# A change to a kernel

A Trainium2 kernel in raw Bass. Each change is traced through the code before it is run; then its result is given, and at the end why.

## The inputs

From the reference program:

~~~python
D_MODEL = 1024
BATCH = 1
SEQ = 2048
DEPTH = 1
HEAD_DIM = 64
CONV_HEADS = 6
CONV_DIM = CONV_HEADS * HEAD_DIM
FOURIER_HEADS = 4
FOURIER_DIM = FOURIER_HEADS * HEAD_DIM
POOL_WINDOWS = (2, 4, 8, 16)
POOL_GROUPS = len(POOL_WINDOWS)
POOL_GROUP_DIM = 96
POOL_DIM = POOL_GROUPS * POOL_GROUP_DIM
MIX_DIM = CONV_DIM + FOURIER_DIM + POOL_DIM
IN_PROJ_DIM = 3 * CONV_DIM + FOURIER_DIM + POOL_DIM
CONV_WIDTH = 3
D_FF = ((8 * D_MODEL // 3 + 255) // 256) * 256
EPS = 1e-6
kernel_name = "hybrid_conv_fourier_pool_encoder"
_drawn_inputs = setup_inputs
def setup_inputs(seed: int = 0) -> dict:
    key = jax.random.key(seed)
    ks = jax.random.split(key, 16)
    f32 = jnp.float32
    nrm = lambda k, shape, fan: jax.random.normal(k, shape, f32) * (fan ** -0.5)
    return {
        "x": jax.random.normal(ks[0], (BATCH, SEQ, D_MODEL), f32),
        "g_mix": 1.0 + 0.02 * jax.random.normal(ks[1], (DEPTH, D_MODEL), f32),
        "w_in": nrm(ks[2], (DEPTH, D_MODEL, IN_PROJ_DIM), D_MODEL),
        "w_conv": nrm(ks[3], (DEPTH, CONV_WIDTH, CONV_DIM), CONV_WIDTH),
        "w_fourier": nrm(ks[4], (DEPTH, FOURIER_HEADS, HEAD_DIM, HEAD_DIM), HEAD_DIM),
        "w_pool": nrm(ks[5], (DEPTH, POOL_GROUPS, POOL_GROUP_DIM, POOL_GROUP_DIM), POOL_GROUP_DIM),
        "pool_scale": 1.0 + 0.02 * jax.random.normal(ks[6], (DEPTH, POOL_DIM), f32),
        "w_out": nrm(ks[7], (DEPTH, MIX_DIM, D_MODEL), MIX_DIM),
        "g_ffn": 1.0 + 0.02 * jax.random.normal(ks[8], (DEPTH, D_MODEL), f32),
        "w1": nrm(ks[9], (DEPTH, D_MODEL, D_FF), D_MODEL),
        "w3": nrm(ks[10], (DEPTH, D_MODEL, D_FF), D_MODEL),
        "w2": nrm(ks[11], (DEPTH, D_FF, D_MODEL), D_FF),
        "g_final": 1.0 + 0.02 * jax.random.normal(ks[12], (D_MODEL,), f32),
    }
def setup_inputs(seed=0):
    import zlib
    import numpy as np
    out = dict(_drawn_inputs(seed))
    spreads = {}
    factors = {'g_mix': 2.682, 'pool_scale': 19.852, 'g_ffn': 20.891, 'g_final': 24.031}
    for name, (base, spread) in spreads.items():
        noise = np.random.default_rng([zlib.crc32(name.encode()), seed]).standard_normal(out[name].shape)
        drawn = base * np.exp(spread * noise) if base else spread * noise
        out[name] = __import__('jax').numpy.asarray(drawn.astype(out[name].dtype))
    for name, factor in factors.items():
        out[name] = (out[name] * factor).astype(out[name].dtype)
    return out
~~~

## The kernel

This version passes the check below. Parts that the changes do not touch are left out, as marked.

~~~python
import concourse.bass as bass
from concourse import mybir
from contextlib import ExitStack
P = 128
S = 2048
D = 1024
KT = D // P
NB = S // 512
CT = 3
FT = 2
CONV = CT * P
FOUR = FT * P
# ... lines 13 to 15 left out
TILES = S // P
R1 = 16
EPS = 1e-6
PAD = 8
# ... lines 20 to 23 left out
class Alloc:
# ... lines 25 to 31 left out
    def sem(self, name):
        return self.stack.enter_context(self.nc.semaphore(name))
    def block(self):
        return self.stack.enter_context(self.nc.Block())
def mm3(nc, out, terms):
    last = len(terms) - 1
    for n, ((a_hi, a_lo), (b_hi, b_lo)) in enumerate(terms):
        nc.tensor.matmul(out, a_hi, b_hi, start=(n == 0), stop=False)
        nc.tensor.matmul(out, a_hi, b_lo, start=False, stop=False)
        ins = nc.tensor.matmul(out, a_lo, b_hi, start=False, stop=(n == last))
    return ins
def split_lo(nc, out, whole, hi):
    return nc.vector.tensor_tensor(out, whole, hi.bitcast(F32), ALU.subtract)
def place(nc, start, *tensors):
    with ExitStack() as stack:
        if start:
            stack.enter_context(nc.sbuf_tensor(f"below_{tensors[0][0]}", [P, start // 4], F32))
        return [stack.enter_context(nc.sbuf_tensor(name, shape, *(dt or [F32])))
                for name, shape, *dt in tensors]
def pair(name, shape):
    return (name + "_hi", shape, F32R), (name + "_lo", shape, F32R)
K = 1024
HALF_K = K // 2
AT_SMALL = 0
AT_R0 = 3 * HALF_K
AT_R1 = AT_R0 + 32 * K
AT_UF = AT_R1 + 32 * K
# ... lines 59 to 64 left out
AT_WP = AT_CONV + 59 * (K // 4)
# ... lines 66 to 72 left out
def stage_ab(nc, t, m, block, ident, ps, uf):
    BT = 4
    NT = 14
    LASTB = NB - 1
    TILES_Z = NT * NB
    HALO = 2 * PAD
    PW = HALO + 512 + PAD
    OW = 512 + PAD
# ... lines 81 to 84 left out
    NCH = FT * MB // CH
    F3_TILES = {10: range(0, 4), 11: range(4, 8), 12: range(8, 12), 13: range(12, 16)}
    CUTS_F = (0, 2, 3, 4, 5, 7, 8)
    CUTS_3 = (0, 2, 4, 6, 8)
    x_v = t["x"].rearrange("o (n p) d -> (o n) p d", p=P)
    w_v = t["w_in"].rearrange("o (k p) c -> p (o k) c", p=P)
# ... lines 91 to 101 stand in the diff
    wp_hi, wp_lo = place(nc, AT_WP, *pair("wp", [P, CT, CT * P]))
    (yp,) = place(nc, AT_YP, ("yp", [P, CT, OW]))
    wp_raw, dft, wf = place(nc, AT_G3, ("wp_raw", [P, CT, CT * P]), ("dft", [P, 2, P]), ("wf", [P, FT, P]))
    m_hi, m_lo, us_hi, us_lo, tw_raw, tw_hi, tw_lo, ab_hi, ab_lo, g = place(
        nc, AT_R0, *pair("m", [P, FT, 3 * P]), *pair("us", [P, 2, FT, P]), ("tw_raw", [P, 2, 2, P]),
        *pair("tw", [P, 2, 2, P]), *pair("ab", [P, 2, FT, 3 * P]), ("g", [P, 2, 2, FT, P]))
    (g3,) = place(nc, AT_X, ("g3", [P, MB, FT, P]))
    g3_hi, g3_lo, t16, t16_hi, t16_lo = place(
        nc, AT_G3, *pair("g3s", [P, 2, CH, P]), ("t16", [P, 64]), *pair("t16", [P, 64]))
# ... lines 111 to 117 stand in the diff
    g3_ld = [m.sem(f"a_g3_ld{i}") for i in range(4)]
    cy_st, py_st = m.sem("a_cy_st"), m.sem("a_py_st")
    zeroed, init = m.sem("a_zeroed"), m.sem("a_init")
    consts_set, sq_done, ms_done, rstd_done, xn_done, tr_done, xhi_done, xlo_done = (
        m.sem(f"a_{n}") for n in ("consts", "sq", "ms", "rstd", "xn", "tr", "xhi", "xlo"))
    whi_done, wlo_done = m.sem("a_whi"), m.sem("a_wlo")
    z_mm = m.sem("a_z_mm")
    act_ev, dve_ev = m.sem("a_act_ev"), m.sem("a_dve_ev")
    tap0, tap1, tap2, conv_done, carried = (m.sem(f"a_{n}") for n in ("tap0", "tap1", "tap2", "conv", "carried"))
    pstep, pool_done = m.sem("a_pstep"), m.sem("a_pool")
    wph, wpl, prh, prl, p_mm, p_ev = (m.sem(f"a_{n}") for n in ("wph", "wpl", "prh", "prl", "p_mm", "p_ev"))
    mix_mm, mhi, mlo = m.sem("f_mix_mm"), m.sem("f_mhi"), m.sem("f_mlo")
# ... lines 130 to 135 stand in the diff
        if h_tile(G):
            return dve_ev, sum(h_tile(x) for x in range(G + 1))
        return act_ev, sum(not h_tile(x) for x in range(G + 1))
    def w_dest(G):
        if G < TILES_Z:
            return w_hi[:, G % 3, :, :], w_lo[:, G % 3, :, :]
        e, j = divmod(G - TILES_Z, 4)
        return tuple(x[:, 2 * j:2 * j + 2, :] for x in wo[e])
    def w_src(G):
        raw = w_raw[:, G % 3, :, :]
        return raw if G < TILES_Z else raw.rearrange("p a b -> p (a b)").rearrange("p (k d) -> p k d", k=2)
    def w_free(engine, G):
        if G < TILES_Z:
            if G >= 3:
                engine.wait_ge(z_mm, G - 2)
        elif G == TILES_Z:
# ... lines 152 to 155 left out
        elif G == TILES_Z + 4:
            engine.wait_ge(z_mm, TILES_Z)
    def next_tile(b, k):
        return BT * (b + 1) + (k - 2) // 3 if b < LASTB and k in (2, 5, 8, 11) else None
    def steps_of(b, k):
        return [STEPS * (k - F_TILES[0]) + j for j in range(STEPS)] if b == LASTB and k in F_TILES else []
    def chunks_of(b, k):
        return F3_TILES.get(k, ()) if b == LASTB else ()
    pieces = [(j, r // P, r % P, r - 96 * j, n) for j in range(4)
              for r, n in ([(0, 96)], [(96, 32), (128, 64)], [(192, 64), (256, 32)], [(288, 96)])[j]]
    NC = 5 + 2 * FT + len(pieces)
    def w_load(sp, G):
        if G >= 3:
            sp.wait_ge(wlo_done, G - 2)
        if G < TILES_Z:
            k = G % NT
            col = 3 * CONV + k * P
            if k >= 5:
                q, r = divmod(k - 5, 3)
                col = (CONV, 2 * CONV, 0)[r] + q * P
            src = w_v[:, :, col:col + P]
        else:
            e, j = divmod(G - TILES_Z, 4)
            rows = (slice(0, 2), slice(2, 6, 3), slice(6, 8), slice(3, 5))[j]
            src = wo_v[:, rows, e * 512:(e + 1) * 512]
        sp.dma_start(w_src(G), src).then_inc(w_ld[G % 3], 16)
    def w_split_hi(act, G):
        act.wait_ge(w_ld[G % 3], 16 * (G // 3 + 1))
        w_free(act, G)
        nc.scalar.activation(w_dest(G)[0], w_src(G), ACT.Copy).then_inc(whi_done, 1)
    def w_split_lo(dve, G):
        dve.wait_ge(whi_done, G + 1)
        split_lo(nc, w_dest(G)[1], w_src(G), w_dest(G)[0]).then_inc(wlo_done, 1)
    def evac(act, G, dst):
        act.wait_ge(z_mm, G + 1)
        nc.scalar.activation(dst, ps[:, 4 + G % 3, :], ACT.Copy).then_inc(act_ev, 1)
    def conv_of(G):
        b, k = divmod(G, NT)
        q = (k - 5) // 3
        return b, q, CT * b + q, 513 if b == LASTB else 512
    def conv_first(act, G):
        b, q, n, W = conv_of(G)
        act.wait_ge(dve_ev, n + 1)
        nc.scalar.activation(X[:, 0:W], ub[:, q, 0:W], ACT.Copy, scale=wconv[:, q, 0:1]).then_inc(tap0, 1)
        if b:
            act.wait_ge(carried, n - CT + 1)
        evac(act, G, bb[:, q, 1:513])
    def conv_rest(dve, G):
# ... lines 204 to 206 left out
        nc.vector.scalar_tensor_tensor(out=X[:, 0:W], in0=ub[:, q, 1:1 + W], scalar=wconv[:, q, 1:2],
                                       in1=X[:, 0:W], op0=ALU.mult, op1=ALU.add).then_inc(tap1, 1)
        dve.wait_ge(tap1, n + 1)
        nc.vector.scalar_tensor_tensor(out=X[:, 0:W], in0=ub[:, q, 2:2 + W], scalar=wconv[:, q, 2:3],
                                       in1=X[:, 0:W], op0=ALU.mult, op1=ALU.add).then_inc(tap2, 1)
        dve.wait_ge(tap2, n + 1)
        dve.wait_ge(act_ev, evacuated(G)[1])
        nc.vector.tensor_tensor(X[:, 0:W], X[:, 0:W], bb[:, q, 0:W], ALU.mult).then_inc(conv_done, 1)
        if b < LASTB:
            dve.wait_ge(conv_done, n + 1)
            nc.vector.tensor_copy(ub[:, q, 0:2], ub[:, q, 512:514])
            nc.vector.tensor_copy(bb[:, q, 0:1], bb[:, q, 512:513]).then_inc(carried, 1)
    def conv_store(sp, G):
        b, q, n, W = conv_of(G)
        sp.wait_ge(conv_done, n + 1)
        c0 = 1 if b == 0 else 0
        t0 = 512 * b - 1
        sp.dma_start(t["yd"][:, q, t0 + c0:t0 + W], X[:, c0:W]).then_inc(cy_st, 16)
# ... lines 225 to 239 stand in the diff
        for dst, src in ((wconv[:, :, :], "wconv"), (invw[:, :], "invw"), (invcnt[:, :, :], "invcnt"),
                         (pscale[:, :], "pscale"), (dft[:, :, :], "dft64")):
            sp.dma_start(dst, t[src]).then_inc(c_ld, 16)
        sp.wait_ge(zeroed, 1)
        for h in range(2 * FT):
            lane = slice(64 * (h % 2), 64 * (h % 2) + 64)
            sp.dma_start(wf[lane, h // 2, lane], t["w_fourier"][0, h, :, :]).then_inc(c_ld, 16)
        for j, tile, p0, r0, n in pieces:
            sp.dma_start(wp_raw[p0:p0 + n, tile, 96 * j:96 * j + 96], t["w_pool"][0, j, r0:r0 + n, :]
                         ).then_inc(c_ld, 16)
        x_load(4)
        def tw_load(n):
            if n >= 2:
                sp.wait_ge(twl, n - 1)
# ... lines 254 to 262 stand in the diff
                    x_load(n)
            if b == LASTB and k == 1:
                sp.wait_ge(z_mm, NT * LASTB)
                tw_load(0)
                tw_load(1)
            for s in steps_of(b, k):
# ... lines 269 to 275 left out
            if b == LASTB and k == 8:
# ... lines 277 to 279 left out
                sp.wait_ge(wpl, 1)
                sp.wait_ge(mix_mm, 1)
                sp.dma_start(t16[:, :], t["t16"]).then_inc(t16_ld, 16)
                for i in range(4):
                    for a in range(4):
                        b0 = i * MB // 4
                        k2 = slice(32 * a + b0, 32 * a + b0 + MB // 4)
# ... lines 287 to 289 left out
            if k == 9:
                sp.wait_ge(p_ev, CT * (b + 1) + (b == LASTB))
                c0, c1 = (PAD if b == 0 else 0), (OW if b == LASTB else 512)
                t0 = 512 * b - PAD
                sp.dma_start(t["yd"][:, CT:2 * CT, t0 + c0:t0 + c1], yp[:, :, c0:c1]).then_inc(py_st, 16)
            if k >= 5 and (k - 5) % 3 == 2:
                if G < TILES_Z - 1:
                    conv_store(sp, G)
    @block.gpsimd
    def _(pool):
        nc.gpsimd.memset(consts[:, 0:1], -0.5)
# ... lines 301 to 322 stand in the diff
            if j == 0 and b >= 2:
# ... lines 324 to 330 stand in the diff
            if n >= 2:
                act.wait_ge(f1_mm, n - 1)
            nc.scalar.activation(us_hi[:, n % 2, :, :], uf_v[:, n, :, :], ACT.Copy).then_inc(ush, 1)
        def step(s):
            if s < R1:
# ... lines 336 to 338 left out
                for c in range(FT):
                    ins = nc.scalar.activation(ab_hi[:, s % 2, c, :], ps[:, 2 * (s % 2) + c, 0:3 * P],
                                               ACT.Copy)
                ins.then_inc(abh, 1)
# ... lines 343 to 345 left out
                nc.scalar.activation(tw_hi[:, s % 2, :, :], tw_raw[:, s % 2, :, :], ACT.Copy).then_inc(twh, 1)
            if s >= 2:
# ... lines 348 to 351 left out
                nc.scalar.activation(g[:, n % 2, :, :, :], ps[:, 7, :].rearrange(
                    "p (c i x) -> p i c x", c=FT, i=2), ACT.Copy).then_inc(g_ev, 1)
        def f3_split(c):
            if c == 0:
                act.wait_ge(t16_ld, 16)
                nc.scalar.activation(t16_hi[:, :], t16[:, :], ACT.Copy).then_inc(t16h, 1)
# ... lines 358 to 361 left out
            nc.scalar.activation(g3_hi[:, c % 2, :, :], g3[:, j * CH:(j + 1) * CH, ct, :], ACT.Copy
                                 ).then_inc(g3h, 1)
        def f3_evac(c):
            j, ct = divmod(c, FT)
            act.wait_ge(f3_mm, c + 1)
            out = uf[:, ct, :].rearrange("p (m b) -> p b m", b=MB)[:, j * CH:(j + 1) * CH, :]
            nc.scalar.activation(out, ps[:, c % 4, 0:64 * CH].rearrange("p (b m) -> p b m", b=CH), ACT.Copy
# ... lines 369 to 390 stand in the diff
                act.wait_ge(mix_mm, 1)
                for c in range(FT):
                    nc.scalar.activation(m_hi[:, c, P:3 * P], ps[:, c, 0:2 * P], ACT.Copy)
                    ins = nc.scalar.activation(m_hi[:, c, 0:P], ps[:, c, P:2 * P], ACT.Copy, scale=-1.0)
                ins.then_inc(mhi, 1)
# ... lines 396 to 401 left out
            if k < 2:
                evac(act, G, uf[:, k, b * 512:(b + 1) * 512])
                if b == LASTB and k == 1:
# ... lines 405 to 407 left out
            elif k < 5:
                i = k - 2
                act.wait_ge(init, 1)
                if b:
                    act.wait_ge(pool_done, CT * (b - 1) + i + 1)
                evac(act, G, pb[:, i, HALO:HALO + 512])
            else:
# ... lines 415 to 420 left out
                elif r == 2:
                    if G < TILES_Z - 1:
                        conv_first(act, G)
            if k == 5 + (b == LASTB):
# ... lines 425 to 427 left out
                w = OW if b == LASTB else 512
                nc.scalar.activation(pr_hi[:, :, 0:w], pooled[:, :, 0:w], ACT.Copy).then_inc(prh, 1)
            if k in (8, 9):
                if k == 8 and b:
                    act.wait_ge(py_st, 16 * b)
                for o in ((0, 1), (2,))[k - 8]:
                    act.wait_ge(p_mm, CT * b + o + 1)
                    nc.scalar.activation(yp[:, o, 0:512], ps[:, 2 + o % 2, :], ACT.Copy,
                                         scale=pscale[:, o:o + 1]).then_inc(p_ev, 1)
                if b == LASTB and k == 9:
                    act.wait_ge(p_mm, CT * NB + 1)
                    for o in range(CT):
                        ins = nc.scalar.activation(yp[:, o, 512:OW], ps[:, 7, o * PAD:(o + 1) * PAD], ACT.Copy,
                                                   scale=pscale[:, o:o + 1])
                    ins.then_inc(p_ev, 1)
            if b < LASTB and k in (0, 2, 5, 8):
                square(BT * (b + 1) + (k + 1) // 3)
            if b == LASTB and k == 9:
                f3_split(0)
                f3_split(1)
    @block.vector
    def _(dve):
# ... lines 450 to 464 stand in the diff
        def chain(ins):
            steps[0] += 1
            ins.then_inc(pstep, 1)
            dve.wait_ge(pstep, steps[0])
        def window_sums(i, b):
            E = PW if b == LASTB else PW - PAD
            U, A, B = pb[:, i, :], sums[:, 0, :], sums[:, 1, :]
# ... lines 472 to 488 left out
        def window_means(i, b, parts):
            E = PW if b == LASTB else PW - PAD
            U = pb[:, i, :]
            for p0, p1, w in parts:
                chain(nc.vector.scalar_tensor_tensor(
                    out=pooled[p0:p1, i, 0:E - 2 * PAD], in0=w[p0:p1, PAD:E - PAD],
                    scalar=invw[p0:p1, i:i + 1], in1=U[p0:p1, PAD:E - PAD], op0=ALU.mult,
                    op1=ALU.subtract))
                if b in (0, LASTB):
                    e, c0 = (0, HALO) if b == 0 else (1, HALO + 512 - PAD)
                    ed = edge[p0:p1, e * PAD:(e + 1) * PAD]
                    chain(nc.vector.tensor_tensor(ed, w[p0:p1, c0:c0 + PAD],
                                                  invcnt[p0:p1, i, e * PAD:(e + 1) * PAD], ALU.mult))
                    chain(nc.vector.tensor_tensor(pooled[p0:p1, i, c0 - PAD:c0], ed, U[p0:p1, c0:c0 + PAD],
                                                  ALU.subtract))
            nc.vector.tensor_copy(U[:, 0:HALO], U[:, 512:512 + HALO]).then_inc(pool_done, 1)
        def step(s):
            if s < R1:
                dve.wait_ge(abh, s + 1)
                for c in range(FT):
                    ins = split_lo(nc, ab_lo[:, s % 2, c, :], ps[:, 2 * (s % 2) + c, 0:3 * P],
                                   ab_hi[:, s % 2, c, :])
                ins.then_inc(abl, 1)
# ... lines 512 to 514 left out
                split_lo(nc, tw_lo[:, s % 2, :, :], tw_raw[:, s % 2, :, :], tw_hi[:, s % 2, :, :]
                         ).then_inc(twl, 1)
        def us(n):
            dve.wait_ge(ush, n + 1)
            split_lo(nc, us_lo[:, n % 2, :, :], uf_v[:, n, :, :], us_hi[:, n % 2, :, :]).then_inc(usl, 1)
        def f3_split(c):
            j, ct = divmod(c, FT)
            if c == 0:
                dve.wait_ge(t16h, 1)
                split_lo(nc, t16_lo[:, :], t16[:, :], t16_hi[:, :]).then_inc(t16l, 1)
            dve.wait_ge(g3h, c + 1)
            split_lo(nc, g3_lo[:, c % 2, :, :], g3[:, j * CH:(j + 1) * CH, ct, :], g3_hi[:, c % 2, :, :]
# ... lines 527 to 553 stand in the diff
                x_lo(n)
            if b == LASTB and k == 0:
                dve.wait_ge(mhi, 1)
                for c in range(FT):
                    split_lo(nc, m_lo[:, c, P:3 * P], ps[:, c, 0:2 * P], m_hi[:, c, P:3 * P])
                    ins = nc.vector.scalar_tensor_tensor(out=m_lo[:, c, 0:P], in0=ps[:, c, P:2 * P],
                                                         scalar=-1.0, in1=m_hi[:, c, 0:P].bitcast(F32),
                                                         op0=ALU.mult, op1=ALU.subtract)
                ins.then_inc(mlo, 1)
            for j, s in enumerate(steps_of(b, k)):
# ... lines 564 to 566 left out
                elif k in (3, 4, 5) and j == 1:
# ... lines 568 to 571 left out
            if b == LASTB and k == 1:
                us(0)
                us(1)
            if 2 <= k < 5:
# ... lines 576 to 578 left out
                if b < LASTB:
                    window_means(k - 2, b, window_sums(k - 2, b))
            elif k >= 5:
                q, r = divmod(k - 5, 3)
                n = CT * b + q
                if r == 1:
# ... lines 585 to 588 left out
                    nc.vector.tensor_tensor(ub[:, q, 2:514], ps[:, 4 + G % 3, :], X[:, 0:512], ALU.mult
                                            ).then_inc(dve_ev, 1)
                elif r == 2:
                    if G < TILES_Z - 1:
                        conv_rest(dve, G)
            if k == 6 + (b == LASTB):
                dve.wait_ge(prh, b + 1)
                w = OW if b == LASTB else 512
                split_lo(nc, pr_lo[:, :, 0:w], pooled[:, :, 0:w], pr_hi[:, :, 0:w]).then_inc(prl, 1)
            if b == LASTB and k == 9:
                f3_split(0)
                f3_split(1)
    @block.tensor
# ... lines 602 to 612 stand in the diff
                pe.wait_ge(wlo_done, G + 1)
                if G >= 3:
                    pe.wait_ge(*evacuated(G - 3))
            xb = xT[G // NT % 2]
            for c in range(c0, c1):
                a, x = (w_hi[:, G % 3, c, :], w_lo[:, G % 3, c, :]), (xb[0][:, c, :], xb[1][:, c, :])
                out = ps[:, 4 + G % 3, :]
                nc.tensor.matmul(out, a[0], x[0], start=(c == 0), stop=False)
                nc.tensor.matmul(out, a[0], x[1], start=False, stop=False)
                ins = nc.tensor.matmul(out, a[1], x[0], start=False, stop=(c == KT - 1))
            if c1 == KT:
                ins.then_inc(z_mm, 1)
        def f1(n):
            pe.wait_ge(usl, n + 1)
            if n == 0:
                pe.wait_ge(mlo, 1)
                pe.wait_ge(p_ev, CT * LASTB)
            if n >= 2:
                pe.wait_ge(abl, n - 1)
            for c in range(FT):
                ins = mm3(nc, ps[:, 2 * (n % 2) + c, 0:3 * P],
                          [((us_hi[:, n % 2, c, :], us_lo[:, n % 2, c, :]), (m_hi[:, c, :], m_lo[:, c, :]))])
            ins.then_inc(f1_mm, 1)
        def f2(n):
# ... lines 637 to 644 left out
            mm3(nc, ps[:, 7, :].rearrange("p (c x) -> p c x", c=FT), terms).then_inc(f2_mm, 1)
        def f3(c):
# ... lines 647 to 649 left out
            for b in range(CH):
                ins = mm3(nc, ps[:, c % 4, b * 64:(b + 1) * 64],
                          [((g3_hi[:, c % 2, b, :], g3_lo[:, c % 2, b, :]), (t16_hi[:, :], t16_lo[:, :]))])
            ins.then_inc(f3_mm, 1)
        def pool_mix(b, o, out, c0, c1):
            tiles = ((0, 1), (0, 1, 2), (1, 2))[o]
            return mm3(nc, out, [((wp_hi[:, i, o * P:(o + 1) * P], wp_lo[:, i, o * P:(o + 1) * P]),
                                  (pr_hi[:, i, c0:c1], pr_lo[:, i, c0:c1])) for i in tiles])
        pe.wait_ge(x_c_ld, 32)
        for n in range(BT):
            transposes(n)
        for G in range(TILES_Z):
            b, k = divmod(G, NT)
            if (n := next_tile(b, k)) is not None:
                transposes(n)
            if k == 0:
                pe.wait_ge(xlo_done, BT * (b + 1))
            if b == LASTB and k == 0:
                pe.wait_ge(c_ld, 16 * NC)
                for c in range(FT):
                    for f in range(2):
                        ins = nc.tensor.matmul(ps[:, c, f * P:(f + 1) * P], dft[:, f, :], wf[:, c, :],
                                               start=True, stop=True)
                ins.then_inc(mix_mm, 1)
# ... lines 674 to 681 left out
            elif chunks_of(b, k):
# ... lines 683 to 690 left out
            if k in (8, 9):
                pe.wait_ge(prl, b + 1)
                pe.wait_ge(wpl, 1)
                for o in ((0, 1), (2,))[k - 8]:
                    if CT * b + o >= 2:
                        pe.wait_ge(p_ev, CT * b + o - 1 if o == 2 else CT * b)
                    if b == LASTB:
                        pe.wait_ge(abl, R1)
                    pool_mix(b, o, ps[:, 2 + o % 2, :], 0, 512).then_inc(p_mm, 1)
                if b == LASTB and k == 9:
                    pe.wait_ge(g_ev, R1)
                    for o in range(CT):
                        ins = pool_mix(b, o, ps[:, 7, o * PAD:(o + 1) * PAD], 512, OW)
                    ins.then_inc(p_mm, 1)
    return dict(wo=wo, wlo=wlo_done, z_mm=z_mm, p_mm=p_mm, g3l=g3l, f3_mm=f3_mm, f3_ev=f3_ev, cy_st=cy_st,
                py_st=py_st, act_ev=act_ev, dve_ev=dve_ev, n_wlo=(TILES_Z + 4, TILES_Z + 8), n_z=TILES_Z,
                n_p=CT * NB + 1, n_f3=NCH, n_act_ev=sum(not h_tile(x) for x in range(TILES_Z)),
                n_dve_ev=sum(h_tile(x) for x in range(TILES_Z)), last=TILES_Z - 1,
                chunks=range(TILES_Z + 4, TILES_Z + 8), w_load=w_load, w_split_hi=w_split_hi,
                w_split_lo=w_split_lo, conv_first=conv_first, conv_rest=conv_rest, conv_store=conv_store)
def stage_cd(nc, t, m, block, ident, ps, uf, ab):
    x_v = t["x"].rearrange("o (n p) d -> (o n) p d", p=P)
# ... lines 713 to 715 left out
    HT = TILES // 2
    FW = GF * P
    XC = KT // 2
# ... lines 719 to 721 left out
    consts, ss, rstd = place(nc, AT_SMALL + 1024, ("cconsts", [P, 2]), ("css", [P, 2]), ("crstd", [P, 2]))
    (raw,) = place(nc, AT_RAW, ("raw", [P, 2, D]))
    (w13_raw,) = place(nc, AT_W13, ("w13_raw", [P, 2, KT, FW]))
    wo = ab["wo"]
    ys_hi, ys_lo, x_in, xm, xn, xt, g_b = place(
# ... lines 727 to 734 left out
    sil, hf, gf_b, junk = place(
        nc, AT_RAW + 8 * K, ("sil", [P, GF, 512]), ("hf", [P, GF, 512]), ("gf_b", [P, D]),
        ("junk", [P, D], mybir.dt.bfloat16))
    g_ld = m.sem("c_g_ld")
    yr_ld = [m.sem(f"c_yr_ld{i}") for i in range(2)]
    x_ld = [m.sem(f"c_x_ld{i}") for i in range(2)]
# ... lines 741 to 747 left out
    sq_done = m.sem("c_sq_done")
# ... lines 749 to 783 left out
    def _(sp):
# ... lines 785 to 788 left out
        def x_load(n, s):
            if later(n):
                sp.wait_ge(xm_done, 2 * n - 2)
            sp.dma_start(x_in[:, s, :], x_v[bass.ds(n, 1), :, :].rearrange("o p d -> p (o d)")
                         ).then_inc(x_ld[s], 16)
# ... lines 794 to 805 left out
        def load_xf(part, b, k):
            c = (2 * part + b) * XC + k
            if c >= 2:
                sp.wait_ge(xfl, c - 1)
            sp.dma_start(raw[:, c % 2, :].rearrange("p (k t) -> p k t", k=2),
                         t["xt"][:, 2 * k:2 * k + 2, (2 * part + b) * 512:(2 * part + b + 1) * 512]
                         ).then_inc(xf_ld[c % 2], 16)
        def load_acc(part, b):
            n0 = part * HT + 4 * b
            sp.dma_start(acc[:, 4 * b:4 * b + 4, :], xm_v[n0:n0 + 4, :, :].rearrange("n p d -> p n d")
                         ).then_inc(acc_ld[part][b], 16)
        def store_out(part, b):
            for n in range(part * HT + 4 * b, part * HT + 4 * b + 4):
                sp.wait_ge(o_done, n + 1)
                sp.dma_start(t["out"][0, n * P:(n + 1) * P, :], acc[:, n % HT, :]).then_inc(o_st[part][b], 16)
# ... lines 821 to 825 left out
        ab["w_load"](sp, ab["chunks"][0])
        ab["w_load"](sp, ab["chunks"][1])
        sp.wait_ge(ab["z_mm"], ab["n_z"])
        x_load(0, 0)
        ab["w_load"](sp, ab["chunks"][2])
        ab["w_load"](sp, ab["chunks"][3])
        x_load(1, 1)
        sp.wait_ge(ab["g3l"], ab["n_f3"])
        sp.dma_start(g_b[:, :], t["g_ffn"].to_broadcast([P, D])).then_inc(g_ld, 16)
# ... lines 835 to 839 left out
        def tile(n, s, more=True):
            if more:
                yr_load(n + 3, (s + 1) % 2)
            store(n, s)
            x_load(n + 2, s)
        tile(0, 0)
        tile(1, 1)
        load13(0)
        with sp.Fori(1, HT // 2) as i:
# ... lines 849 to 864 stand in the diff
        sp.wait_ge(tr_done, TILES)
        for s in range(2):
            sp.wait_ge(xm_st[s], 16 * HT)
            sp.wait_ge(xt_st[s], 16 * HT)
        load2(0)
        for b in range(2):
            load_acc(0, b)
        sp.dma_start(gf_b[:, :], t["g_final"].to_broadcast([P, D])).then_inc(gf_ld, 16)
# ... lines 873 to 881 left out
        for k in range(XC):
            load_xf(1, 0, k)
        sp.wait_ge(w2l, GROUPS)
        load2(0)
        for k in range(XC):
            load_xf(1, 1, k)
# ... lines 888 to 904 left out
    def _(pool):
        nc.gpsimd.memset(consts[:, 0:1], -0.5)
        nc.gpsimd.memset(consts[:, 1:2], EPS).then_inc(consts_set, 1)
        pool.wait_ge(consts_set, 1)
        def rms(n, s, squares, mean, root):
            pool.wait_ge(squares, n + 1)
            nc.gpsimd.tensor_tensor(ss[:, s:s + 1], ss[:, s:s + 1], consts[:, 1:2], ALU.add
                                    ).then_inc(mean, 1)
            pool.wait_ge(mean, n + 1)
            nc.gpsimd.tensor_tensor(rstd[:, s:s + 1], ss[:, s:s + 1], consts[:, 0:1], ALU.pow
                                    ).then_inc(root, 1)
        with pool.Fori(0, TILES // 2) as i:
            for s in range(2):
                rms(2 * i + s, s, sq_done, ms_done, rstd_done)
        for s in range(2):
            rms(s, s, fsq, fms, frs)
        with pool.Fori(1, TILES // 2) as i:
# ... lines 922 to 925 left out
    def _(act):
# ... lines 927 to 930 left out
        def ys(n, s, i):
            act.wait_ge(yr_ld[s], 16 * (i + 1))
            slot_free(act, n)
            nc.scalar.activation(ys_hi[:, s, 0:2 * CT, :], ysraw[:, s, :, :], ACT.Copy).then_inc(ys_h, 1)
            if isinstance(n, int) and n == 0:
                act.wait_ge(ab["f3_ev"], ab["n_f3"])
            nc.scalar.activation(ys_hi[:, s, 2 * CT:KT, :], uf[:, :, bass.ds(n * P, P)], ACT.Copy
                                 ).then_inc(yf_h, 1)
        def square(n, s):
            act.wait_ge(xm_done, 2 * n + 2)
            if later(n):
                act.wait_ge(tr_done, n - 1)
            nc.scalar.activation(xn[:, s, :], xm[:, s, :], ACT.Square, scale=D ** -0.5,
                                 accum_out=ss[:, s:s + 1]).then_inc(sq_done, 1)
        def evac(n, s, i=0):
# ... lines 946 to 948 left out
            for b in range(2):
                ins = nc.scalar.activation(xt[:, s, 4 * b:4 * b + 4, :].rearrange("p k t -> p (k t)"),
                                           ps[:, 4 + 2 * s + b, :], ACT.Copy)
            ins.then_inc(xt_done, 1)
        def xf_split(part, b, k):
            c = (2 * part + b) * XC + k
            act.wait_ge(xf_ld[c % 2], 16 * (c // 2 + 1))
            if part and k == 0:
                act.wait_ge(up_mm, 2 * UB * (GROUPS - 1) + UB * (b + 1))
            nc.scalar.activation(xf[b][0][:, 2 * k:2 * k + 2, :],
                                 raw[:, c % 2, :].rearrange("p (k t) -> p k t", k=2), ACT.Copy
                                 ).then_inc(xfh, 1)
        def w13_split(g, f):
# ... lines 962 to 965 left out
            for w in range(2):
                nc.scalar.activation(w13_hi[:, f, w, :, :], w13_raw[:, w, :, f * P:(f + 1) * P],
                                     ACT.Copy).then_inc(w13h, 1)
        def w2_split(g):
# ... lines 970 to 972 left out
            nc.scalar.activation(w2_hi[:, :, :], w2_raw[:, :, :], ACT.Copy).then_inc(w2h, 1)
        def activate(g, b, f):
# ... lines 975 to 978 left out
            nc.scalar.activation(sil[:, f, :], ps[:, 2 * f, :], ACT.Silu).then_inc(sil_done, 1)
            act.wait_ge(hf_done, n + 1)
            nc.scalar.activation(h_hi[:, b, f, :], hf[:, f, :], ACT.Copy).then_inc(hh, 1)
        def final_square(part, b):
            for j in range(4):
                n = part * HT + 4 * b + j
# ... lines 985 to 989 left out
                nc.scalar.activation(junk[:, :], acc[:, 4 * b + j, :], ACT.Square, scale=D ** -0.5,
                                     accum_out=ss[:, n % 2:n % 2 + 1]).then_inc(fsq, 1)
        ys(0, 0, 0)
        for c in ab["chunks"]:
            ab["w_split_hi"](act, c)
        ys(1, 1, 0)
        ab["conv_first"](act, ab["last"])
        for s in range(2):
            ys(2 + s, s, 1)
            square(s, s)
            evac(s, s)
        with act.Fori(1, HT // 2) as i:
            for s in range(2):
                ys(2 * i + 2 + s, s, i + 1)
                square(2 * i + s, s)
                evac(2 * i + s, s, i)
        for n in range(HT, TILES - 2):
# ... lines 1007 to 1014 stand in the diff
        evac(TILES - 2, 0, HT - 1)
        square(TILES - 1, 1)
        w13_split(0, 1)
        evac(TILES - 1, 1, HT - 1)
        act.wait_ge(o_mm, 2 * TILES)
        for k in range(XC):
            if k == 2:
                activate(0, 0, 0)
            xf_split(0, 1, k)
# ... lines 1024 to 1037 left out
        for k in range(XC):
            xf_split(1, 0, k)
# ... lines 1040 to 1042 left out
        for k in range(XC):
            xf_split(1, 1, k)
# ... lines 1045 to 1055 left out
    def _(dve):
        def ys(n, s):
            dve.wait_ge(ys_h, n + 1)
            split_lo(nc, ys_lo[:, s, 0:2 * CT, :], ysraw[:, s, :, :], ys_hi[:, s, 0:2 * CT, :]
                     ).then_inc(ys_l, 1)
            dve.wait_ge(yf_h, n + 1)
            split_lo(nc, ys_lo[:, s, 2 * CT:KT, :], uf[:, :, bass.ds(n * P, P)], ys_hi[:, s, 2 * CT:KT, :]
                     ).then_inc(yf_l, 1)
        def residual(n, s, i=0, halves=range(2)):
            dve.wait_ge(x_ld[s], 16 * (i + 1))
# ... lines 1066 to 1068 left out
            for b in halves:
                dve.wait_ge(o_mm, n + 2 * b + 1 if isinstance(n, int) and n < 2 else 2 * n + b + 1)
                nc.vector.tensor_tensor(xm[:, s, b * 512:(b + 1) * 512], ps[:, 2 * s + b, :],
                                        x_in[:, s, b * 512:(b + 1) * 512], ALU.add
                                        ).then_inc(xm_done, 1)
        def norm(n, s):
            dve.wait_ge(rstd_done, n + 1)
            nc.vector.scalar_tensor_tensor(out=xn[:, s, :], in0=xm[:, s, :],
                                           scalar=rstd[:, s:s + 1], in1=g_b[:, :], op0=ALU.mult,
                                           op1=ALU.mult).then_inc(xn_done, 1)
        def xf_split(part, b, k):
            c = (2 * part + b) * XC + k
            dve.wait_ge(xfh, c + 1)
            split_lo(nc, xf[b][1][:, 2 * k:2 * k + 2, :], raw[:, c % 2, :].rearrange("p (k t) -> p k t", k=2),
                     xf[b][0][:, 2 * k:2 * k + 2, :]).then_inc(xfl, 1)
        def w13_split(g, f):
            for w in range(2):
                dve.wait_ge(w13h, 2 * GF * g + 2 * f + w + 1)
                split_lo(nc, w13_lo[:, f, w, :, :], w13_raw[:, w, :, f * P:(f + 1) * P],
                         w13_hi[:, f, w, :, :]).then_inc(w13l, 1)
        def w2_split(g):
            dve.wait_ge(w2h, g + 1)
            split_lo(nc, w2_lo[:, :, :], w2_raw[:, :, :], w2_hi[:, :, :]).then_inc(w2l, 1)
        def activate(g, b, f):
# ... lines 1093 to 1096 left out
            nc.vector.tensor_tensor(hf[:, f, :], ps[:, 2 * f + 1, :], sil[:, f, :], ALU.mult
                                    ).then_inc(hf_done, 1)
            dve.wait_ge(hh, n + 1)
            split_lo(nc, h_lo[:, b, f, :], hf[:, f, :], h_hi[:, b, f, :]).then_inc(hl, 1)
        def add(g, b):
            for j in range(DB):
# ... lines 1103 to 1110 left out
                nc.vector.tensor_tensor(part_of, ps[:, 4 + j % 4, :], part_of, ALU.add
                                        ).then_inc(acc_done, 1)
        def final_norm(part, b):
            for j in range(4):
                n = part * HT + 4 * b + j
                dve.wait_ge(frs, n + 1)
                nc.vector.scalar_tensor_tensor(out=acc[:, 4 * b + j, :], in0=acc[:, 4 * b + j, :],
                                               scalar=rstd[:, n % 2:n % 2 + 1], in1=gf_b[:, :],
                                               op0=ALU.mult, op1=ALU.mult).then_inc(o_done, 1)
        ys(0, 0)
        for c in ab["chunks"]:
            ab["w_split_lo"](dve, c)
# ... lines 1123 to 1125 left out
        for s in range(2):
            residual(s, s)
            ys(2 + s, s)
            norm(s, s)
        with dve.Fori(1, HT // 2) as i:
            for s in range(2):
                residual(2 * i + s, s, i)
                ys(2 * i + 2 + s, s)
                norm(2 * i + s, s)
        for n in range(HT, TILES - 2):
# ... lines 1136 to 1143 stand in the diff
        w13_split(0, 0)
        residual(TILES - 1, 1, HT - 1, (1,))
        norm(TILES - 1, 1)
        w13_split(0, 1)
        for k in range(XC):
            if k == 2:
                activate(0, 0, 0)
            xf_split(0, 1, k)
# ... lines 1152 to 1170 left out
        for k in range(XC):
            xf_split(1, 0, k)
# ... lines 1173 to 1177 left out
        for k in range(XC):
            xf_split(1, 1, k)
# ... lines 1180 to 1197 left out
    def _(pe):
        def products(n, s, halves=range(2)):
            for b in halves:
# ... lines 1201 to 1204 left out
                for k in range(KT):
# ... lines 1206 to 1210 left out
                    out = ps[:, 2 * s + b, :]
                    nc.tensor.matmul(out, a[0], w[0], start=(k == 0), stop=False)
                    nc.tensor.matmul(out, a[0], w[1], start=False, stop=False)
                    ins = nc.tensor.matmul(out, a[1], w[0], start=False, stop=(k == KT - 1))
                ins.then_inc(o_mm, 1)
        def transposes(n, s):
# ... lines 1217 to 1219 left out
            for k in range(KT):
                ins = nc.tensor.transpose(ps[:, 4 + 2 * s + k // 4, (k % 4) * P:(k % 4 + 1) * P],
                                          xn[:, s, k * P:(k + 1) * P], ident[:, :])
            ins.then_inc(tr_done, 1)
# ... lines 1224 to 1231 left out
        with pe.Fori(1, TILES // 2 - 1) as i:
# ... lines 1233 to 1236 left out
        products(TILES - 1, 1)
        transposes(TILES - 2, 0)
        def up(g, b):
            for f in range(GF):
                n = 2 * UB * g + UB * b + f
                for w in range(2):
# ... lines 1243 to 1246 left out
                    elif n == 0 and w == 0:
                        pe.wait_ge(xm_done, 2 * TILES)
                    if isinstance(g, int) and g % GROUPS == 0 and f == 0 and w == 0:
                        pe.wait_ge(xfl, (2 * (g // GROUPS) + b + 1) * XC)
                    ins = mm3(nc, ps[:, 2 * f + w, :],
# ... lines 1252 to 1255 left out
                ins.then_inc(up_mm, 1)
        def down(g, b):
# ... lines 1258 to 1260 left out
            for j in range(DB):
# ... lines 1262 to 1264 left out
                elif n == 0:
                    pe.wait_ge(xt_done, TILES)
# ... lines 1267 to 1287 left out
def encoder_layer(nc, t):
    with Alloc(nc) as m:
        (ident,) = place(nc, AT_SMALL, ("ident", [P, P]))
        (uf,) = place(nc, AT_UF, ("uf", [P, FT, S]))
        ps = m.stack.enter_context(nc.psum_tensor("ps", [P, 8, 512], F32))
# ... lines 1293 to 1295 left out
def shape_constants():
# ... lines 1297 to 1300 left out
    norm = 1.0 / np.sqrt(S * hd)
# ... lines 1302 to 1346 left out
~~~

## The check

Each version is built for the chip and then run in the instruction-level simulator with its race detector on. The run must end, and the outputs must be finite and agree with the reference within bounds. A version can fail by a data race, a semaphore race, a deadlock, NaN or inf, wrong values, a read of memory that it has not written, or a refusal by the build. The simulator fills memory that was never written with NaN and refuses most reads of bytes that still belong to an earlier tile.

## Change 1, to the kernel above

~~~diff
--- before.py
+++ after.py
@@ -91,11 +91,12 @@
     wo_v = t["w_out"].rearrange("o (k p) d -> p (o k) d", p=P)
     wconv, invw, invcnt, edge, ss, rstd, consts, pscale = place(
         nc, AT_SMALL + 512, ("wconv", [P, CT, 3]), ("invw", [P, CT]), ("invcnt", [P, CT, 2 * PAD]),
-        ("edge", [P, 2 * PAD]), ("ss", [P, 2]), ("rstd", [P, 2]), ("consts", [P, 2]),
+        ("edge", [P, 2 * PAD]), ("ss", [P, 4]), ("rstd", [P, 4]), ("consts", [P, 2]),
         ("pscale", [P, CT]))
     xT = [place(nc, at, *pair(f"xT{s}", [P, KT, 512])) for s, at in enumerate((AT_R0, AT_R1))]
     w_hi, w_lo, w_raw = place(nc, AT_W, *pair("w", [P, 3, KT, P]), ("w_raw", [P, 3, KT, P]))
     x_in, xn, g_b = place(nc, AT_X, ("x_in", [P, 2, D]), ("xn", [P, 2, D]), ("g_b", [P, D]))
+    x_in2, xn2 = place(nc, AT_R1, ("x_in2", [P, 2, D]), ("xn2", [P, 2, D]))
     pb, sums, pooled = place(nc, AT_POOL, ("pb", [P, CT, PW]), ("sums", [P, 2, PW]), ("pooled", [P, CT, OW]))
     pr_hi, pr_lo = place(nc, AT_PR, *pair("pr", [P, CT, OW]))
     X, ub, bb = place(nc, AT_CONV, ("X", [P, 514]), ("ub", [P, CT, 516]), ("bb", [P, CT, 514]))
@@ -111,7 +112,7 @@
     wo = [place(nc, at, *pair(f"wo{e}", [P, KT, 512])) for e, at in enumerate((AT_R0, AT_R1))]
     c_ld, x_c_ld = m.sem("a_c_ld"), m.sem("a_x_c_ld")
     t16_ld = m.sem("a_t16_ld")
-    x_ld = [m.sem(f"a_x_ld{i}") for i in range(2)]
+    x_ld = [m.sem(f"a_x_ld{i}") for i in range(BT)]
     w_ld = [m.sem(f"a_w_ld{i}") for i in range(3)]
     tw_ld = [m.sem(f"a_tw_ld{i}") for i in range(2)]
     g_st = [m.sem(f"a_g_st{i}") for i in range(2)]
@@ -130,6 +131,12 @@
     ush, usl, twh, twl = (m.sem(f"f_{n}") for n in ("ush", "usl", "twh", "twl"))
     f1_mm, abh, abl, f2_mm, g_ev = (m.sem(f"f_{n}") for n in ("f1_mm", "abh", "abl", "f2_mm", "g_ev"))
     t16h, t16l, g3h, g3l, f3_mm, f3_ev = (m.sem(f"f_{n}") for n in ("t16h", "t16l", "g3h", "g3l", "f3_mm", "f3_ev"))
+    def x_slot(n):
+        if n in (2, 3):
+            return x_in2[:, n - 2, :], xn2[:, n - 2, :], slice(n, n + 1)
+        return x_in[:, n % 2, :], xn[:, n % 2, :], slice(n % 2, n % 2 + 1)
+    def t_banks(n):
+        return (2, 3) if n in (1, 3) else (0, 1)
     def h_tile(G):
         return G % NT >= 5 and (G % NT - 5) % 3 == 1
     def evacuated(G):
@@ -225,15 +232,15 @@
     @block.sync
     def _(sp):
         def x_load(n):
-            if n >= 2:
+            if n >= BT:
                 sp.wait_ge(xn_done, n - 1)
-            sp.dma_start(x_in[:, n % 2, :], x_v[n, :, :]).then_inc(x_ld[n % 2], 16)
+            sp.dma_start(x_slot(n)[0], x_v[n, :, :]).then_inc(x_ld[n if n < BT else n % 2], 16)
         x_load(0)
         sp.dma_start(g_b[:, :], t["g_mix"].to_broadcast([P, D])).then_inc(x_c_ld, 16)
         sp.dma_start(ident[:, :], t["ident"]).then_inc(x_c_ld, 16)
         x_load(1)
+        x_load(2)
         w_load(sp, 0)
-        x_load(2)
         x_load(3)
         w_load(sp, 1)
         w_load(sp, 2)
@@ -254,9 +261,11 @@
             sp.dma_start(tw_raw[:, n % 2, :, :], t["tw"][:, n, :, :]).then_inc(tw_ld[n % 2], 16)
         for G in range(TILES_Z):
             b, k = divmod(G, NT)
-            w_load(sp, G + 3)
-            if G == TILES_Z - 1:
-                w_load(sp, G + 4)
+            if G < TILES_Z - 4:
+                w_load(sp, G + 3)
+            else:
+                for x in ((G + 3, G + 4), (G + 4, G + 5), (G + 5,), ())[G - TILES_Z + 4]:
+                    w_load(sp, x)
             if b < LASTB and k in (0, 3, 6, 9):
                 n = BT * (b + 1) + k // 3 + 1
                 if n < TILES:
@@ -301,22 +310,22 @@
         nc.gpsimd.memset(consts[:, 1:2], EPS).then_inc(consts_set, 1)
         pool.wait_ge(consts_set, 1)
         for n in range(TILES):
-            s = slice(n % 2, n % 2 + 1)
+            s = x_slot(n)[2]
             pool.wait_ge(sq_done, n + 1)
             nc.gpsimd.tensor_tensor(ss[:, s], ss[:, s], consts[:, 1:2], ALU.add).then_inc(ms_done, 1)
             pool.wait_ge(ms_done, n + 1)
-            if n >= 2:
+            if n >= BT:
                 pool.wait_ge(xn_done, n - 1)
             nc.gpsimd.tensor_tensor(rstd[:, s], ss[:, s], consts[:, 0:1], ALU.pow).then_inc(rstd_done, 1)
     @block.scalar
     def _(act):
         def square(n):
-            act.wait_ge(x_ld[n % 2], 16 * (n // 2 + 1))
-            if n >= 2:
+            act.wait_ge(x_ld[n if n < BT else n % 2], 16 if n < BT else 16 * (n // 2))
+            if n >= BT:
                 act.wait_ge(tr_done, n - 1)
                 act.wait_ge(rstd_done, n - 1)
-            nc.scalar.activation(xn[:, n % 2, :], x_in[:, n % 2, :], ACT.Square, scale=D ** -0.5,
-                                 accum_out=ss[:, n % 2:n % 2 + 1]).then_inc(sq_done, 1)
+            xi, xo, st = x_slot(n)
+            nc.scalar.activation(xo, xi, ACT.Square, scale=D ** -0.5, accum_out=ss[:, st]).then_inc(sq_done, 1)
         def x_hi(n):
             b, j = divmod(n, BT)
             act.wait_ge(tr_done, n + 1)
@@ -324,7 +333,7 @@
                 act.wait_ge(z_mm, NT * (b - 1))
             for i in range(2):
                 ins = nc.scalar.activation(xT[b % 2][0][:, 4 * i:4 * i + 4, j * P:(j + 1) * P],
-                                           ps[:, i, :].rearrange("p (k t) -> p k t", k=4), ACT.Copy)
+                                           ps[:, t_banks(n)[i], :].rearrange("p (k t) -> p k t", k=4), ACT.Copy)
             ins.then_inc(xhi_done, 1)
         uf_v = uf[:, :, :].rearrange("p c (n r) -> p r c n", r=R1)
         def us(n):
@@ -369,22 +378,24 @@
                                  ).then_inc(f3_ev, 1)
         square(0)
         square(1)
+        x_hi(0)
+        square(2)
+        x_hi(1)
+        square(3)
         w_split_hi(act, 0)
-        act.wait_ge(x_c_ld, 32)
-        for n in range(BT):
-            x_hi(n)
-            if n + 2 < BT:
-                square(n + 2)
-            if n == 0:
-                w_split_hi(act, 1)
-        act.wait_ge(c_ld, 16 * NC)
-        nc.scalar.activation(wp_hi[:, :, :], wp_raw[:, :, :], ACT.Copy).then_inc(wph, 1)
+        x_hi(2)
+        x_hi(3)
+        w_split_hi(act, 1)
         for G in range(TILES_Z):
             b, k = divmod(G, NT)
-            w_split_hi(act, G + 2)
-            if k == NT - 1 and b == LASTB:
-                w_split_hi(act, TILES_Z + 2)
-                w_split_hi(act, TILES_Z + 3)
+            if G < TILES_Z - 3:
+                w_split_hi(act, G + 2)
+            else:
+                for x in ((G + 2, G + 3), (G + 3, G + 4), (G + 4,))[G - TILES_Z + 3]:
+                    w_split_hi(act, x)
+            if G == 1:
+                act.wait_ge(c_ld, 16 * NC)
+                nc.scalar.activation(wp_hi[:, :, :], wp_raw[:, :, :], ACT.Copy).then_inc(wph, 1)
             if (n := next_tile(b, k)) is not None:
                 x_hi(n)
             if b == LASTB and k == 0:
@@ -450,15 +461,15 @@
         uf_v = uf[:, :, :].rearrange("p c (n r) -> p r c n", r=R1)
         def norm(n):
             dve.wait_ge(rstd_done, n + 1)
-            nc.vector.scalar_tensor_tensor(out=xn[:, n % 2, :], in0=x_in[:, n % 2, :],
-                                           scalar=rstd[:, n % 2:n % 2 + 1], in1=g_b[:, :], op0=ALU.mult,
+            xi, xo, st = x_slot(n)
+            nc.vector.scalar_tensor_tensor(out=xo, in0=xi, scalar=rstd[:, st], in1=g_b[:, :], op0=ALU.mult,
                                            op1=ALU.mult).then_inc(xn_done, 1)
         def x_lo(n):
             b, j = divmod(n, BT)
             dve.wait_ge(xhi_done, n + 1)
             for i in range(2):
                 sel = (slice(None), slice(4 * i, 4 * i + 4), slice(j * P, (j + 1) * P))
-                ins = split_lo(nc, xT[b % 2][1][sel], ps[:, i, :].rearrange("p (k t) -> p k t", k=4),
+                ins = split_lo(nc, xT[b % 2][1][sel], ps[:, t_banks(n)[i], :].rearrange("p (k t) -> p k t", k=4),
                                xT[b % 2][0][sel])
             ins.then_inc(xlo_done, 1)
         steps = [0]
@@ -527,27 +538,32 @@
                      ).then_inc(g3l, 1)
         nc.vector.memset(wf[:, :, :], 0.0)
         nc.vector.memset(wp_raw[:, :, :], 0.0).then_inc(zeroed, 1)
-        nc.vector.memset(pb[:, :, :], 0.0)
-        nc.vector.memset(ub[:, :, :], 0.0)
-        nc.vector.memset(bb[:, :, :], 0.0).then_inc(init, 1)
+        for buf, first, end in ((pb, HALO, HALO + 512), (ub, 2, 514), (bb, 1, 513)):
+            nc.vector.memset(buf[:, :, 0:first], 0.0)
+            ins = nc.vector.memset(buf[:, :, end:], 0.0)
+        ins.then_inc(init, 1)
         dve.wait_ge(x_c_ld, 32)
         norm(0)
         norm(1)
-        for n in range(BT):
-            x_lo(n)
-            if n + 2 < BT:
-                norm(n + 2)
-            if n < 2:
-                w_split_lo(dve, n)
-        dve.wait_ge(wph, 1)
-        split_lo(nc, wp_lo[:, :, :], wp_raw[:, :, :], wp_hi[:, :, :]).then_inc(wpl, 1)
+        x_lo(0)
+        norm(2)
+        x_lo(1)
+        norm(3)
+        w_split_lo(dve, 0)
+        x_lo(2)
+        x_lo(3)
+        w_split_lo(dve, 1)
         dve.wait_ge(init, 1)
         for G in range(TILES_Z):
             b, k = divmod(G, NT)
-            w_split_lo(dve, G + 2)
-            if k == NT - 1 and b == LASTB:
-                w_split_lo(dve, TILES_Z + 2)
-                w_split_lo(dve, TILES_Z + 3)
+            if G < TILES_Z - 3:
+                w_split_lo(dve, G + 2)
+            else:
+                for x in ((G + 2, G + 3), (G + 3, G + 4), (G + 4,))[G - TILES_Z + 3]:
+                    w_split_lo(dve, x)
+            if G == 1:
+                dve.wait_ge(wph, 1)
+                split_lo(nc, wp_lo[:, :, :], wp_raw[:, :, :], wp_hi[:, :, :]).then_inc(wpl, 1)
             if b < LASTB and k in (1, 3, 6, 9):
                 norm(BT * (b + 1) + k // 3)
             if (n := next_tile(b, k)) is not None:
@@ -602,11 +618,11 @@
     def _(pe):
         def transposes(n):
             pe.wait_ge(xn_done, n + 1)
-            if n:
-                pe.wait_ge(xlo_done, n)
+            if n >= 2:
+                pe.wait_ge(xlo_done, n - 1 if n < BT else n)
             for k in range(KT):
-                ins = nc.tensor.transpose(ps[:, k // 4, (k % 4) * P:(k % 4 + 1) * P],
-                                          xn[:, n % 2, k * P:(k + 1) * P], ident[:, :])
+                ins = nc.tensor.transpose(ps[:, t_banks(n)[k // 4], (k % 4) * P:(k % 4 + 1) * P],
+                                          x_slot(n)[1][:, k * P:(k + 1) * P], ident[:, :])
             ins.then_inc(tr_done, 1)
         def product(G, c0, c1):
             if c0 == 0:
@@ -849,16 +865,16 @@
             for s in range(2):
                 tile(2 * i + s, s)
         for n in range(HT, TILES - 2):
+            tile(n, n % 2, n + 3 < TILES)
             if n == HT:
                 for s in range(2):
                     sp.wait_ge(xt_st[s], 16 * (HT // 2))
                 load_xf(0, 0, 0)
                 load_xf(0, 0, 1)
-            elif n < HT + XC - 1:
-                load_xf(0, 0, n - HT + 1)
-            elif n >= TILES - 4:
-                load_xf(0, 1, n - TILES + 4)
-            tile(n, n % 2, n + 3 < TILES)
+            elif n in (HT + 2, HT + 3):
+                load_xf(0, 0, n - HT)
+            elif n >= HT + 4:
+                load_xf(0, 1, n - HT - 4)
         for s in range(2):
             store(TILES - 2 + s, s)
             load_xf(0, 1, 2 + s)
@@ -1007,8 +1023,8 @@
             ys(n + 2, n % 2, n // 2 + 1)
             square(n, n % 2)
             evac(n, n % 2, n // 2)
-            if HT < n <= HT + XC:
-                xf_split(0, 0, n - HT - 1)
+            if n >= HT + 2:
+                xf_split(0, 0, n - HT - 2)
         square(TILES - 2, 0)
         act.wait_ge(o_mm, 2 * TILES - 1)
         w13_split(0, 0)
@@ -1136,8 +1152,8 @@
             residual(n, n % 2, n // 2)
             ys(n + 2, n % 2)
             norm(n, n % 2)
-            if HT < n <= HT + XC:
-                xf_split(0, 0, n - HT - 1)
+            if n >= HT + 2:
+                xf_split(0, 0, n - HT - 2)
         residual(TILES - 2, 0, HT - 1)
         norm(TILES - 2, 0)
         residual(TILES - 1, 1, HT - 1, (0,))
~~~

### Trace

**Step 1, the hunks in order.**
- `ss` and `rstd` grow to `[P, 4]`. `x_in2` and `xn2` are placed at `AT_R1`.
- `x_ld` grows from 2 to `BT` = 4 semaphores.
- `x_slot` and `t_banks` are added. Tiles 2 and 3 use the new buffers and columns; tiles 1 and 3 use banks 2, 3.
- SP: `x_load` waits from n = 4 on, the order of loads changes, and so does the tail of `w_load` calls.
- Pool and ACT: slots through `x_slot`, thresholds changed, `x_hi` banks. ACT's `x_c_ld` wait is dropped, the prologue is reordered, `wp_hi` moves to G == 1, and the split tail changes.
- DVE: `norm`, `x_lo`, halo-only memsets, prologue, `wp_lo` at G == 1, split tail.
- PE: `transposes` waits and banks.
- Stage CD: `load_xf` follows `tile`; `xf_split(0, 0, ·)` starts at n = 10.

**Step 2, space.** At `AT_SMALL + 512` the sizes are 36+12+192+64+16+16+8+12 = 356 bytes, and 480 with each padded to 32, below the 512 available before `cconsts` at +1024. `x_in2` and `xn2` take 8 KiB each, the 16 KiB of `xT1_hi`; `AT_UF` starts 32 KiB after `AT_R1`. `rstd[:, 3:4]` is an ordinary `[P, 1]` fp32 scalar.

**Step 3, does `xT[1]` overwrite a live `x_in2` or `xn2`?** The first writer is `x_hi(4)`, at G = 2, after `act.wait_ge(tr_done, n + 1)` = 5. PE finishes matmuls in program order, so transposes 2 and 3 have read `xn2`. Transpose 3 waited for `xn_done` 4, so norms 2 and 3 have read `x_in2`. The squares precede on ACT and were joined through pool to those norms. The `tr_done` wait covers the overlap.

**Step 4, `x_ld` counts.** Semaphore 0 gets n = 0 (16), 4 (32), 6 (48). `square(4)` waits for `16 * (4 // 2)` = 32, `square(5)` for 32 on semaphore 1, `square(6)` for 48, `square(15)` for 112 after n = 1, 5, 7, 9, 11, 13, 15, seven loads. All exact. Can increments from two loads mix? `x_load(4)` waits for `xn_done` 3, after `square(0)` passed its wait; `x_load(6)` waits for 5, after norm 4. One load per semaphore is in flight.

**Step 5, statistics and x buffers.** Tile 4 reuses column 0. `square(4)` waits for `tr_done` 3 and `rstd_done` 3, past tile 0's readers. Pool waits for `xn_done` 3 before `rstd[:, 0:1]` is rewritten, so norm 0 has read it. For n = 6 the threshold 5 covers norm 4. Tiles 2 and 3 have fresh columns and need no such wait.

**Step 6, PSUM banks.** Transposes 0 to 3 use (0,1), (2,3), (0,1), (2,3). Tile 2 waits for `xlo_done` 1, tile 3 for 2: the previous users of those banks. Tile 4 uses (0,1) and waits for 4; tile 5 waits for 5. Each `x_lo(n)` waits for `xhi_done`, so ACT and DVE do not share a bank. ACT on tile 1's banks beside PE on tile 2's touches different banks. `pool_mix` first writes bank 2 at G = 8, after PE waited `xlo_done` 4 at k = 0. No collision.

**Step 7, does the prologue close a cycle?** ACT: squares 0, 1; hi 0; square 2; hi 1; square 3; w 0; hi 2; hi 3; w 1. DVE: norms 0, 1; lo 0; norm 2; lo 1; norm 3; w 0; lo 2; lo 3; w 1. Hi 2 needs transpose 2, which needs norm 2 and lo 0, both needing only ACT work already issued. DVE's w 0 needs `whi_done` 1, before hi 2 on ACT. SP issues w 0 and x 3 without waits. The order advances.

**Step 8, removed waits.** ACT reads neither `g_b` nor `ident`; DVE and PE keep their `x_c_ld` waits. The `c_ld` wait now comes at G = 1. ACT's first `wconv` use is at k = 7. DVE's first `invw` use is at k = 2, after it waits for `wph` at G = 1, which follows ACT's `c_ld` wait. SP issues all 15 such loads (5 + 4 + 6) before `x_load(4)`. PE waits for `wpl` before using `wp`.

**Step 9, is a column read that no memset writes now?** `pb` is zero at 0:16 and 528:536; evacuation fills 16:528. Early blocks use E = 528, the last 536. `ub` is zero at 0:2 and 514:516, product at 2:514; the last block reads to 514. `bb` is zero at 0 and 513, filled at 1:513. Interiors are written by `evac` or DVE before use. The last memset carries `init`, on DVE's in-order queue, and ACT waits for it at k = 2. Lines 472 to 488 are left out, but E bounds the visible windows.

**Step 10, weight tail.** SP loads 54 at G = 51; 55, 56 at 52; 57, 58 at 53; 59 at 54. ACT and DVE split 54 at 52; 55, 56 at 53; 57, 58 at 54; 59 at 55. Nothing is missing or doubled. Could SP block itself? Load 56 needs `wlo_done` 54, at DVE's G = 51 head. Load 58 needs 56, at DVE's G = 53 head, whose prior body needs no SP work after `conv_store(52)`'s predecessors. That store is issued at the end of SP G = 52. ACT's split 58 is at G = 54, after DVE can finish 55. Load 59 needs 57, reached at DVE G = 53. All advance.

**Step 11, is wo chunk 56 one tile early for `AT_R0`?** The guard in `w_free` at `G == TILES_Z` is left out (152 to 155) and unchanged. It is reached at k = 11. PE's `g_ev` wait for `R1` at k = 9, and ACT's pool evacuation after it, show the Fourier steps were consumed by then, so a guard on them cannot block there.

**Step 12, the xf loads.** Tiles 10 to 13 split k = 0 to 3 on both engines. Loads c = 0, 1 follow tile 8, c = 2 tile 10, c = 3 tile 11, c = 4 tile 12, c = 5 tile 13. c = 2 waits for `xfl` 1, from DVE n = 10, which needs x 10 (tile 8) and yr 12 (tile 9). c = 5 waits for 4, from DVE n = 13, needing yr 15 (tile 12) and c = 3. No cycle.

**Step 13, can `store(8)` help meet `xt_st[0]` ≥ 64?** The Trainium skill (DMA: Bandwidth & Descriptors) warns that two DMAs sharing a semaphore can fill each other's count. SP now issues tile 8's store before this wait. That store needs `evac(8, 0, 4)`, which overwrites `xt` slot 0 and must follow store 6's completion. Its waits (946 to 948) and `store` itself are left out; the argument `i` = 4 fits a wait for 64. With that wait the count is already 64 when store 8 issues. No visible line contradicts this, so it remains a residual risk.

**Step 14, weighing.** No fault is established. The riskiest new access is `x_in2`/`xn2` under `xT[1]`, closed by `act.wait_ge(tr_done, n + 1)`; the moved `xt_st` wait is the main uncertainty. The forecast is a pass.

Verdict before the run: it passes the check (chance of passing: 86 in 100).

### Result

The version passed the check.

## Why change 1 passed

A near version failed with a semaphore race:

~~~text
SemaphoreRace: Activation (I-414) waits for semaphore $103 a_x_ld0 >= 16, which can be met by SP (I-52) (incremented it to 16) and also by SP (I-56) (incremented it to 32): on hardware the wait may pass after either.
~~~

From that version to this one:

~~~diff
--- before.py
+++ after.py
@@ -113,5 +113,5 @@
     c_ld, x_c_ld = m.sem("a_c_ld"), m.sem("a_x_c_ld")
     t16_ld = m.sem("a_t16_ld")
-    x_ld = [m.sem(f"a_x_ld{i}") for i in range(2)]
+    x_ld = [m.sem(f"a_x_ld{i}") for i in range(BT)]
     w_ld = [m.sem(f"a_w_ld{i}") for i in range(3)]
     tw_ld = [m.sem(f"a_tw_ld{i}") for i in range(2)]
@@ -235,5 +235,5 @@
             if n >= BT:
                 sp.wait_ge(xn_done, n - 1)
-            sp.dma_start(x_slot(n)[0], x_v[n, :, :]).then_inc(x_ld[n % 2], 16)
+            sp.dma_start(x_slot(n)[0], x_v[n, :, :]).then_inc(x_ld[n if n < BT else n % 2], 16)
         x_load(0)
         sp.dma_start(g_b[:, :], t["g_mix"].to_broadcast([P, D])).then_inc(x_c_ld, 16)
@@ -321,5 +321,5 @@
     def _(act):
         def square(n):
-            act.wait_ge(x_ld[n % 2], 16 * (n // 2 + 1))
+            act.wait_ge(x_ld[n if n < BT else n % 2], 16 if n < BT else 16 * (n // 2))
             if n >= BT:
                 act.wait_ge(tr_done, n - 1)
~~~

The easiest place to break was the `x_ld` count. In the passing kernel `x_load(2)` first waited for `xn_done` 1, so `square(0)` had already passed its wait when the second load on semaphore 0 was issued. The change replaces `if n >= 2:` by `if n >= BT:`, so loads 0 to 3 are issued with no such wait.

The near version kept `x_ld[n % 2]` with two semaphores. Loads 0 and 2 then both raised `a_x_ld0` unordered. The message says that Activation's wait for 16 (I-414) could be met by SP I-52 or I-56. Only `square(0)` waits for 16 on `a_x_ld0`, and the increments to 16 and to 32 are those of loads 0 and 2. The message supplies the checker's rule. The Trainium skill's DMA page gives the chip's reason: engines finish independently, so a later DMA's partial increments can fill an earlier one's count.

Here `x_ld[n if n < BT else n % 2]` gives each of the first four loads its own semaphore. Later loads reuse 0 and 1. Load 4 waits for `xn_done` 3, after square 0 and norm 0. Semaphore 0 then reads 32, and `square(4)` waits for `16 * (4 // 2)` = 32. Load 6 waits for `xn_done` 5, so norm 4 is done, and `square(6)` waits for 48. `x_slot` gives tiles 2 and 3 their own buffers, so the early loads overwrite nothing live.

The trace in hindsight. The forecast was right. Step 4 decided it: it asked whether increments from two loads can mix, and its counts hold on recounting (32, 32, 48, and 112 after seven loads on semaphore 1). Steps 3 and 5 rightly close the new buffers and statistics columns.

Step 14 ranked the buffer overlap as riskiest, while the near version broke at the count that step 4 closed. Steps 9, 11 and 13 rested partly on left-out lines. The pass settles them for the checker; no run on a chip is shown.

To carry over. When a change drops a wait so that more DMA loads are in flight, check that each load in flight has its own semaphore or that every wait on a shared one counts all the loads that can be in flight on it, apart from those held by a wait until that wait has passed or its count is already reached, and recount every later threshold where a semaphore is reused.
